# A change to a kernel

A Trainium2 kernel in Tile. Each change is traced through the code before it is run; then its result is given, and at the end why.

## The inputs

From the reference program:

~~~python
D_MODEL = 1024
BATCH = 1
SEQ = 512
DEPTH = 2
GRID_W = 64
CTX_LEN = 256
QBLK = 128
ROPE_THETA = 10000.0
NORM_EPS = 1e-6
N_BRANCH = 4
BRANCH_W = D_MODEL // 4
SGU_CHUNK = 128
SGU_GROUPS = 4
MLA_HEADS = 4
MLA_Q_RANK = D_MODEL // 4
MLA_KV_RANK = D_MODEL // 8
MLA_NOPE = 64
MLA_ROPE = 32
MLA_V = BRANCH_W // MLA_HEADS
CONV_W = 3
GQA_HEADS = 4
GQA_KV_HEADS = 2
GQA_HEAD_DIM = BRANCH_W // GQA_HEADS
N_GROUPS = 4
EXPERTS_PER_GROUP = 8
N_EXPERTS = N_GROUPS * EXPERTS_PER_GROUP
TOP_K = 2
D_EXPERT = D_MODEL // 4
MOE_BLK = 128
SPLIT_SIZES = (BRANCH_W, BRANCH_W,
               MLA_Q_RANK, MLA_KV_RANK, MLA_ROPE,
               BRANCH_W, BRANCH_W, BRANCH_W,
               GQA_HEADS * GQA_HEAD_DIM, GQA_KV_HEADS * GQA_HEAD_DIM, GQA_KV_HEADS * GQA_HEAD_DIM)
D_IN = sum(SPLIT_SIZES)
kernel_name = 'hybrid_gated_mixers_hmoe_dit'
_drawn_inputs = setup_inputs
def setup_inputs(seed: int = 0) -> dict:
    key = jax.random.key(seed)
    ks = iter(jax.random.split(key, 40))
    D = D_MODEL
    L = DEPTH
    def nrm(shape, scale):
        return jax.random.normal(next(ks), shape, jnp.float32) * scale
    def gain(shape):
        return 1.0 + nrm(shape, 0.02)
    return {
        'x': nrm((BATCH, SEQ, D), 1.0),
        'c': nrm((BATCH, D), 1.0),
        'ctx': nrm((BATCH, CTX_LEN, D), 1.0),
        'c_ctx': nrm((D,), 1.0),
        'w_ada': nrm((L, D, 6 * D), 0.5 * D ** -0.5),
        'b_ada': nrm((L, 6 * D), 0.02),
        'w_in': nrm((L, D, D_IN), D ** -0.5),
        'sgu_gain': gain((L, BRANCH_W)),
        'w_sgu': nrm((L, SGU_GROUPS, SGU_CHUNK, SGU_CHUNK), SGU_CHUNK ** -0.5),
        'b_sgu': gain((L, SGU_GROUPS, SGU_CHUNK)),
        'mla_q_gain': gain((L, MLA_Q_RANK)),
        'w_uq': nrm((L, MLA_Q_RANK, MLA_HEADS * (MLA_NOPE + MLA_ROPE)), MLA_Q_RANK ** -0.5),
        'mla_kv_gain': gain((L, MLA_KV_RANK)),
        'w_ukv': nrm((L, MLA_KV_RANK, MLA_HEADS * (MLA_NOPE + MLA_V)), MLA_KV_RANK ** -0.5),
        'w_conv': nrm((L, CONV_W, BRANCH_W), CONV_W ** -0.5),
        'gqa_q_gain': gain((L, GQA_HEAD_DIM)),
        'gqa_k_gain': gain((L, GQA_HEAD_DIM)),
        'w_gate': nrm((L, N_BRANCH, D, D), D ** -0.5),
        'b_gate': nrm((L, N_BRANCH, D), 0.02),
        'w_branch': nrm((L, N_BRANCH, BRANCH_W, D), BRANCH_W ** -0.5),
        'w_out': nrm((L, D, D), D ** -0.5),
        'w_group_router': nrm((L, D, N_GROUPS), D ** -0.5),
        'b_group_router': nrm((L, N_GROUPS), 0.01),
        'w_expert_router': nrm((L, D, N_EXPERTS), D ** -0.5),
        'b_expert_router': nrm((L, N_EXPERTS), 0.01),
        'w_expert_gate_up': nrm((L, N_EXPERTS, D, 2 * D_EXPERT), D ** -0.5),
        'w_expert_down': nrm((L, N_EXPERTS, D_EXPERT, D), D_EXPERT ** -0.5),
        'final_gain': gain((D,)),
    }
def setup_inputs(seed=0):
    import zlib
    import numpy as np
    out = dict(_drawn_inputs(seed))
    spreads = {}
    factors = {'ctx': 3.55,
     'sgu_gain': 8.0,
     'b_sgu': 7.095,
     'mla_q_gain': 8.0,
     'mla_kv_gain': 8.0,
     'gqa_q_gain': 8.0,
     'gqa_k_gain': 8.0,
     'b_gate': 8.0,
     'b_group_router': 5.569,
     'b_expert_router': 6.176,
     'final_gain': 3.12}
    for name, (base, spread) in spreads.items():
        noise = np.random.default_rng([zlib.crc32(name.encode()), seed]).standard_normal(out[name].shape)
        drawn = base * np.exp(spread * noise) if base else spread * noise
        out[name] = jnp.asarray(drawn.astype(out[name].dtype))
    for name, factor in factors.items():
        out[name] = (out[name] * factor).astype(out[name].dtype)
    return out
~~~

## The kernel

This version passes the check below. Parts that the changes do not touch are left out, as marked.

~~~python
import math
from contextlib import ExitStack
import concourse.bass as bass
import concourse.tile as tile
from concourse import mybir
from concourse._compat import with_exitstack
F32 = mybir.dt.float32
F32R = mybir.dt.float32r
F16 = mybir.dt.float16
I32 = mybir.dt.int32
U32 = mybir.dt.uint32
AF = mybir.ActivationFunctionType
# ... lines 13 to 15 left out
DRAM = bass.MemoryType.DRAM
D = 1024
P = 128
NCTX = 256
NLAT = 512
NTOK = 768
KT = D // P
EPS = 1e-6
NE = 32
# ... lines 25 to 27 left out
NSL = 64
FIRST = (0, 8, 16, 24, 1)
HEAVY = (12, 10)
RG = (4, 3)
RX = (4, 6)
@with_exitstack
def backbone(ctx: ExitStack, tc: tile.TileContext, x, c, ctx_in, c_ctx, w_ada, b_ada, w_in, sgu_gain, w_sgu,
# ... lines 35 to 38 left out
    in_order = set()
    class Engine:
        def __init__(self, e, name):
            self.e, self.name = e, name
        def __getattr__(self, op):
            f = getattr(self.e, op)
            def issue(*a, **k):
                ins = f(*a, **k)
# ... lines 47 to 50 left out
    V, S, T, G = (Engine(e, n) for e, n in ((nc.vector, "V"), (nc.scalar, "S"), (nc.tensor, "T"), (nc.gpsimd, "G")))
    dma = nc.sync.dma_start
    dmag = nc.gpsimd.dma_start
    def pool(name, side, bufs=1):
        return tc.tile_pool(name=name, bufs=bufs, side=side, reuse_waits="tile")
# ... lines 56 to 74 left out
    def faster(g, n):
        for j, _ in enumerate(g):
            if j % n == n - 1:
                yield
    def once(g):
        g()
        yield
    cst = ctx.enter_context(pool("cst", "left"))
    dram = ctx.enter_context(tc.tile_pool(name="dram", bufs=1, space=DRAM))
    def tap(name, ap):
        if dbg is not None and name in dbg:
# ... lines 86 to 95 stand in the diff
    V.memset(ones1, 1.0)
    onesm = cst.tile([P, 2, P], F32, name="onesm")
    V.memset(onesm[:, 0, :], 1.0 / 256)
    V.memset(onesm[:, 1, :], 1.0 / 128)
    epst = cst.tile([P, 1], F32, name="epst")
    V.memset(epst, EPS)
    trih = cst.tile([P, P], F16, name="trih")
    oneh = cst.tile([P, P], F16, name="oneh")
    V.memset(oneh, 1.0)
    ada_d = dram.tile([2, 2, 6 * D], F32, name="ada_d")
# ... lines 106 to 112 stand in the diff
    def split(hi, lo, src, scale=None, e=None):
        if scale is None:
            S.copy(hi, src)
            (e or V).tensor_tensor(out=lo, in0=src, in1=hi.bitcast(F32), op=ALU.subtract)
        else:
            S.mul(hi, src, scale)
            V.scalar_tensor_tensor(out=lo, in0=src, scalar=scale, in1=hi.bitcast(F32), op0=ALU.mult,
                                   op1=ALU.subtract)
    def mm3(o, l, r, first, last):
        T.matmul(o, l[1], r[0], start=first, stop=False)
        T.matmul(o, l[0], r[1], start=False, stop=False)
        T.matmul(o, l[0], r[0], start=False, stop=last)
    def rsqrt_steps(pl, src, n, scale, tag, rows=P, muls=()):
        r = pl.tile([P, rows], F32, tag=tag + "r", bufs=2 if rows < 8 else 1, name="rs_r")[:, 0:n]
        t = pl.tile([P, rows], F32, tag=tag + "t", bufs=2 if rows < 8 else 1, name="rs_t")[:, 0:n]
        S.activation(r, src, AF.Abs_reciprocal_sqrt, bias=epst, scale=float(scale))
        yield
        V.scalar_tensor_tensor(out=t, in0=src, scalar=EPS / scale, in1=r, op0=ALU.add, op1=ALU.mult)
        V.scalar_tensor_tensor(out=t, in0=t, scalar=-0.5 * scale, in1=r, op0=ALU.mult, op1=ALU.mult)
        for m in muls:
            V.tensor_tensor(out=m, in0=m, in1=r, op=ALU.mult)
        for m in muls or (r,):
            V.scalar_tensor_tensor(out=m, in0=t, scalar=1.5, in1=m, op0=ALU.add, op1=ALU.mult)
        yield r
# ... lines 137 to 148 left out
        S.activation(th, cr, AF.Tanh, scale=0.5)
        V.scalar_tensor_tensor(out=th, in0=th, scalar=1.0, in1=cr, op0=ALU.add, op1=ALU.mult)
        V.tensor_scalar(out=th, in0=th, scalar1=0.5, scalar2=None, op0=ALU.mult)
        pt = ps("ax")
# ... lines 153 to 171 left out
        pt = ps("ax")[:, 0:P]
# ... lines 173 to 180 left out
    def ada_group(l, g, pl, ps, tag, first=None):
# ... lines 182 to 193 left out
        V.tensor_tensor(out=a, in0=pa, in1=bt, op=ALU.add)
# ... lines 195 to 209 left out
    def norm_tile(pl, src, tag, jk):
        ss = pl.tile([P, 1], F32, tag=tag + "ss", bufs=2, name="ss")
        S.activation(jk, src, AF.Square, accum_out=ss)
        return rsqrt(pl, ss, 1, 1.0 / D, tag, 1)
    def norm_first(pl, ps, hnh, hnl, first):
        xT = pl.tile([P, KT, NTOK], F32, name="xT0")
# ... lines 216 to 221 left out
            xt = pl.tile([P, D], F32, tag="xn", bufs=2, name="xn")
# ... lines 223 to 229 left out
        for _ in range(5):
# ... lines 231 to 233 left out
        for _ in ag:
            pass
        for k in range(KT):
            for i, (c0, n) in ((1, CTXC), (0, LATC)):
                o, sc, sh = xT[:, k, c0:c0 + n], modT[0][:, i, 1, k:k + 1], modT[0][:, i, 0, k:k + 1]
                if k % 2:
                    S.activation(o, o, AF.Identity, bias=sh, scale=sc)
                else:
                    V.tensor_scalar(out=o, in0=o, scalar1=sc, scalar2=sh, op0=ALU.mult, op1=ALU.add)
            if k < 2:
                yield
            split(hnh[:, k, :], hnl[:, k, :], xT[:, k, :], e=G if k in (2, 5) else V)
        in_order.clear()
    def norm1(l, pl, ps, order, early, get, hnh, hnl):
        xn, hs_, rs = {}, {}, {}
        junk = pl.tile([P, D], F32, name="junk")
# ... lines 250 to 262 stand in the diff
            pt = ps()
            for a in range(2):
                for b in range(2):
                    k = 2 * k2 + a
                    T.transpose(pt[:, (2 * a + b) * P:(2 * a + b + 1) * P], xn[t + b][:, k * P:(k + 1) * P], ident)
            m = pl.tile([P, 2, 256], F32, tag="xm", bufs=3, name="xm")
            for a in range(2):
# ... lines 270 to 274 left out
                else:
                    S.activation(m[:, a, :], pt[:, 256 * a:256 * a + 256], AF.Identity, bias=sh, scale=sc)
            yield
            ks, cs = slice(2 * k2, 2 * k2 + 2), slice(t * P, t * P + 256)
            if k2 % 2:
                split(hnh[:, ks, cs], hnl[:, ks, cs], m)
            else:
                V.tensor_copy(hnh[:, ks, cs], m)
# ... lines 283 to 303 stand in the diff
                next(rs[t])
# ... lines 305 to 318 stand in the diff
    def mixer(l, sl, sr, get_hs, hs_done, first_raw=()):
        q0 = 0 if l == 0 else NCTX
        nq = NTOK - q0
        chq = [CTXC, LATC] if l == 0 else [LATC]
        cha = [CTXC, LATC]
        vt = vecT[l]
        hnp = ExitStack()
        hp = hnp.enter_context(pool(f"hn{l}", sl))
        hnh = hp.tile([P, KT, NTOK], F32R, name=f"hnh{l}")
        hnl = hp.tile([P, KT, NTOK], F32R, name=f"hnl{l}")
        ys, rings = ExitStack(), ExitStack()
        def open_right():
            yp = ys.enter_context(pool(f"y{l}", sr))
            yt = yp.tile([P, 2, 2, nq], F32, name=f"y_{l}")
# ... lines 333 to 336 left out
            w = rp.tile([P, 2048], F32, tag="raw", bufs=2, name="raw_in").rearrange("p (k f) -> p k f", k=KT)
            dma(w[:, :, 0:n], w_in[l, :, c0:c0 + n].rearrange("(k p) f -> p k f", p=P))
            return w
        def wtile(p_, m=P, bufs=2):
# ... lines 341 to 348 left out
        if l == 0:
            nf = norm_first(n1p, b, hnh, hnl, prepare(n1p, b))
# ... lines 351 to 393 left out
        order = [0, 256, 1184, 1440, 928, 1696, 512, 768, 1952]
        width = {768: 160}
        raws = dict(zip(order[2 * l:], first_raw))
# ... lines 397 to 440 left out
        ws = ap.tile([P, 4, P], F32, name="ws")
# ... lines 442 to 540 left out
        ws_ = [prep(job) for job in acj[:2 + 2 * l]]
# ... lines 542 to 571 left out
        def wk(n, tag, bufs=1, p_=tw):
            return p_.tile([P, 256 if tag == "mq0" else NLAT], F32, tag=tag, bufs=bufs, name=tag)[:, 0:n]
        def wpair(n, nm, p_=tp):
            return tuple(p_.tile([P, n], F32R, name=f"{nm}{x_}{l}") for x_ in "hl")
        def scaled(o, n, gain, tag, bufs):
            qg = wk(n, tag, bufs)
            S.activation(qg, o, AF.Copy, scale=gain)
            sq = wk(n, "sq", 2)
            S.activation(sq, o, AF.Square)
            return qg, sq
# ... lines 582 to 681 left out
        uqr = rp.tile([P, 2048], F32, tag="raw", bufs=2, name="raw_uq")
# ... lines 683 to 685 left out
        uqf = rp.tile([P, 2048], F32, tag="raw", bufs=2, name="uqf")[:, 0:1024]
# ... lines 687 to 699 left out
        for s_ in range(2):
# ... lines 701 to 766 left out
        pairs = [(lambda: gqa_pair(0), d_values, y32[3][:, 0, :]),
                 (lambda: gqa_pair(1), d_values, y32[3][:, 1, :]),
                 (lambda: mla_ready(0), b_values(0), y32[1][:, 0, :]),
                 (lambda: mla_ready(1), b_values(1), y32[1][:, 1, :])]
# ... lines 771 to 831 left out
        def units():
# ... lines 833 to 882 left out
        b = Banks(f"pg{l}", pj=3, pb=3, pa=1)
        gts, gw = ExitStack(), ExitStack()
        mp_ = gts.enter_context(pool(f"ms{l}", sr))
        npair = nq // 256
        mring = mp_.ring(npair * 8192)
        mf = [[mring.tile([P, 256], F32, name=f"mf{j}_{ft}_{l}") for ft in range(KT)] for j in range(npair)]
        ms = []
        mlo = [mp_.tile([P, KT, 256], F32R, tag=f"mlo{j}", bufs=1, name=f"mlo{j}_{l}") for j in range(npair)]
# ... lines 891 to 902 stand in the diff
        seq = [(bi, i, ft) for bi, i in enumerate((0, 2, 3, 1)) for ft in range(KT)]
        cur, ycs = {}, {}
        yr = {i: [y32[i][:, j, :] for j in range(2)] for i in (1, 3)}
        def gate_weights(n_):
            if n_ == len(seq):
                wr = gp.tile([P, 2048], F32, tag="raw", bufs=RG[l], name="raw_o").rearrange("p (k f) -> p k f", k=KT)
                dma(wr, w_out[l, :, 0:256].rearrange("(k p) f -> p k f", p=P))
                for k4 in range(2):
                    ks = slice(4 * k4, 4 * k4 + 4)
                    split(wA[0][:, ks, :], wA[1][:, ks, :], wr[:, ks, :])
# ... lines 913 to 917 left out
            if f == 0:
                wr = gp.tile([P, 2048], F32, tag="raw", bufs=RG[l], name="raw_g").rearrange("p (k f) -> p k f", k=KT)
                fs = slice(256 * f2, 256 * f2 + 256)
# ... lines 921 to 941 left out
        for n_, (bi, i, ft) in enumerate(seq):
# ... lines 943 to 980 left out
        for _ in ex:
# ... lines 982 to 989 left out
        for j in range(npair):
            raw_m.append(lambda: mring.tile([P, 2048], F32, name="raw_m"))
            raw_m.append(lambda j=j: mp_.tile([P, 2048], F32, tag=f"mlo{j}", bufs=1, name="raw_l"))
        raw_w = [lambda x_=x_: mp_.tile([P, 2048], F32, tag="woA" + x_, bufs=1, name="raw_a") for x_ in "hl"]
        return (ms, mlo, wA, y32, raw_m[:-2] + raw_w + raw_m[-2:]), done
    def post(l, sl, sr, mixed, ms_done, res_src):
        mh, ml, wA, y32, later = mixed
        t0 = 0 if l == 0 else 2
        nt = 6 - t0
        ntok = nt * P
        st = ExitStack()
        pp = st.enter_context(pool(f"post{l}", sl))
        hs = pp.tile([P, nt, D], F32, name=f"hs{l}")
        raws = {}
        rx = [pp.tile([P, 2048], F32, name=f"rx{j}_{l}") for j in range(RX[l])]
        lastp = ExitStack()
        slots_w = rx[3:] + rx[:3] + later + [lambda j=j: state["late"].tile([P, 2048], F32, name=f"late{j}_{l}")
                                             for j in range(4)]
        state = {}
        nh = HEAVY[l]
        units = [(p_,) for p_ in range(len(FIRST))]
        single = [(p_,) for p_ in range(len(FIRST), nh)]
        pairs = [(p_, p_ + 1) for p_ in range(nh, NE, 2)]
        a_ = 0
        for j, pr_ in enumerate(pairs):
            units.append(pr_)
            while a_ < len(single) and (a_ + 1) * len(pairs) <= (j + 1) * len(single):
                units.append(single[a_])
# ... lines 1018 to 1031 stand in the diff
            if callable(slots_w[s_]):
                slots_w[s_] = slots_w[s_]()
            r = slots_w[s_]
            raws[p_, i] = r.rearrange("p (k f) -> p k f", k=4 if i < 2 else 2)
            src = gu[512 * i:512 * i + 512, :] if i < 2 else dn
            dma(raws[p_, i], src.rearrange("(p k) f -> p k f", p=P))
        o, orr, rts = ExitStack(), ExitStack(), ExitStack()
        rr = rts.enter_context(pool(f"route{l}", sr))
        op = o.enter_context(pool(f"op{l}", sl))
        rp = orr.enter_context(pool(f"oring{l}", sr))
        b = Banks(f"po{l}", po=3, tr=2, r=1, rk=1, ix=1)
# ... lines 1043 to 1047 left out
        ws = [wA, wB, wA, wB]
# ... lines 1049 to 1053 left out
        yf = y32["t"].rearrange("p i j q -> p (i j q)")
# ... lines 1055 to 1080 left out
        def prefetch(n):
            for _ in range(n):
                if rest:
                    p_, i = rest.pop(0)
                    if p_ < len(FIRST):
                        load(p_, i, w_gu[l, FIRST[p_]], w_dn[l, FIRST[p_]])
                        continue
                    if p_ not in regs:
                        regs[p_] = nc.values_load(eid[0:1, p_:p_ + 1], engines=[mybir.EngineType.SP], min_val=0,
                                                  max_val=NE - 1)
                    load(p_, i, *(w[l, bass.ds(regs[p_], 1)].rearrange("o d f -> (o d) f") for w in (w_gu, w_dn)))
        prefetch(RX[l] - 3)
        lg = rr.tile([P, nt, 40], F32, name=f"lg{l}")
        V.memset(lg[:, :, 4:8], 0.0)
# ... lines 1095 to 1103 stand in the diff
        gm = rr.tile([P, nt], F32, name=f"gm{l}")
        half = nt // 2
        before = rr.tile([P, NE], F16, name=f"before{l}")
        V.memset(before, 0.0)
        Ms = []
        for a in range(2):
            Ms.append(rr.tile([P, half + 1, NE], F16, name=f"M{a}{l}"))
            V.memset(Ms[a][:, half, :], 0.0)
        pix = b("ix")[0:NE, 0:P]
        def first_hot(oh, mx, src, tag):
            sh = list(src.shape)
# ... lines 1115 to 1132 left out
        def route(a):
            ts = slice(a * half, (a + 1) * half)
# ... lines 1135 to 1151 left out
            second = first_hot(eh[:, 1], mx[:, 1], l2, "e")
# ... lines 1153 to 1158 left out
            for _ in second:
                yield
            V.tensor_tensor(out=oh4[:, 1], in0=ehg[1], in1=gb, op=ALU.mult)
            M = Ms[a]
            V.tensor_tensor(out=M[:, 0:half, :], in0=oh[:, 0], in1=oh[:, 1], op=ALU.add)
            yield
            pr = b("rk")[:, 0:(half + 1) * NE].rearrange("p (t e) -> p t e", e=NE)
            T.matmul(pr, oneh, before[:, None, :].to_broadcast([P, half + 1, NE]), start=True, stop=False)
            for t in range(half):
                T.matmul(pr[:, t + 1:half + 1, :], oneh, M[:, t:t + 1, :].to_broadcast([P, half - t, NE]), start=False,
                         stop=False)
# ... lines 1170 to 1176 stand in the diff
                V.tensor_tensor(out=t32[:, c_], in0=oh[:, c_], in1=pr[:, 0:half, :], op=ALU.mult)
            V.reduce_sum(rk[:, :, ts], t32, axis=AX.X)
            if a == 0:
                V.tensor_tensor(out=before, in0=M[:, 0, :], in1=M[:, 1, :], op=ALU.add)
                for t in range(2, half):
                    V.tensor_tensor(out=before, in0=before, in1=M[:, t, :], op=ALU.add)
            yield
            R_ = rr.tile([P, 2, half, P], F16, tag="R", bufs=1, name="R_")
            for c_ in range(2):
                V.tensor_tensor(out=R_[:, c_], in0=iot[:, None, :].to_broadcast([P, half, P]),
                                in1=rk[:, c_, ts, None].to_broadcast([P, half, P]), op=ALU.is_equal)
# ... lines 1188 to 1193 left out
            kr, kd, ec = (rr.tile([NE, n], F32, name=f"k{x_}{l}") for x_, n in (("r", NE), ("d", NE), ("c", 4)))
            V.tensor_tensor(out=kr, in0=pr[0:NE, half, :], in1=keyb, op=ALU.add)
            V.tensor_tensor(out=kd, in0=kr, in1=ident[0:NE, 0:NE], op=ALU.mult)
            V.reduce_sum(ec[:, 0:1], kd, axis=AX.X)
            V.tensor_scalar(out=kd, in0=kr, scalar1=ec[:, 0:1], scalar2=None, op0=ALU.is_gt)
            V.reduce_sum(rank, kd, axis=AX.X)
            V.tensor_scalar(out=perm, in0=iot[0:NE, 0:NE], scalar1=rank, scalar2=None, op0=ALU.is_equal)
            ps = rr.tile([NE, P], F32, name=f"pixs{l}")
# ... lines 1202 to 1213 stand in the diff
            cn = rr.tile([1, 4], F32, name=f"cn{l}")
            V.reduce_max(cn[:, 0:1], pe[:, NE:NE + nh], axis=AX.X)
            V.reduce_max(cn[:, 1:2], pe[:, NE + nh:2 * NE], axis=AX.X)
            V.tensor_scalar(out=cn[:, 0:1], in0=cn[:, 0:1], scalar1=-float(P), scalar2=0.0, op0=ALU.add, op1=ALU.max)
            V.tensor_scalar(out=cn[:, 1:2], in0=cn[:, 1:2], scalar1=-float(NSL), scalar2=0.0, op0=ALU.add, op1=ALU.max)
            V.tensor_tensor(out=cn[:, 2:3], in0=cn[:, 0:1], in1=cn[:, 1:2], op=ALU.add)
            V.tensor_copy(cni, cn[:, 2:3])
        def placed(pt, ps):
            T.matmul(pt[:, 0:nh], ps, perm[:, 0:nh], start=True, stop=True)
# ... lines 1223 to 1232 left out
        def choice_weights():
            vc = rr.tile([P, 2, nt], F32, name=f"vc{l}")
            l8 = rr.tile([P, nt, 8], F32, name=f"l8{l}")
            for a in range(2):
                ts = slice(a * half, (a + 1) * half)
# ... lines 1238 to 1245 left out
            pg = softmax_exp(lg[:, :, 0:4], gm, 4, f"gs{l}")
# ... lines 1247 to 1259 left out
        def router_sets():
# ... lines 1261 to 1269 left out
            for i in sets:
# ... lines 1271 to 1275 left out
                ts = tmp[:, 640:676]
# ... lines 1277 to 1281 left out
                ws = rp.tile([P, KT, 36], F32, name=f"wrs{i}_{l}")
# ... lines 1283 to 1298 left out
        def norm2(t, i):
# ... lines 1300 to 1315 left out
            for a in range(2):
                fs = slice(512 * a, 512 * a + 512)
# ... lines 1318 to 1321 left out
        order = [(qr, t) for qr in range(2) for t in range(nt)] + [(2, 0)]
# ... lines 1323 to 1325 left out
        early = {}
        def product(qr, t, ks):
            if 0 in ks:
                early[qr, t] = b("po")[:, 0:256]
            for k in ks:
                ts = slice(t % 2 * P, t % 2 * P + P)
# ... lines 1332 to 1335 left out
        for qr, t in order:
# ... lines 1337 to 1339 left out
            fs = slice(256 * qr, 256 * qr + 256)
# ... lines 1341 to 1362 left out
        state["late"] = lastp.enter_context(pool(f"late{l}", sl))
        wv = state["wv"] = state["late"].tile([P, 2, nt, NE], F32, name=f"wv{l}")
        in_order.add("V")
        for _ in route(1):
            pass
        in_order.clear()
        prefetch(len(slots_w) - len(thirds) + len(rest))
# ... lines 1370 to 1381 stand in the diff
        return R_
    def slots(pl, rk, vt_, wv, nt, b):
        pi, pw = b("ax")[:, 0:NE], b("h")[:, 0:NE]
        for c_ in range(2):
            for t in range(nt):
# ... lines 1387 to 1403 stand in the diff
        mp = mo.enter_context(pool(f"moe{l}", sr))
        b = Banks(f"pm{l}", tr=2, gu=2, h=1, y=1, ax=1)
        xgs = [yf[:, j * D:(j + 1) * D] for j in range(yf.shape[1] // D)]
        while len(xgs) < 3:
            xgs.append(mp.tile([P, D], F32, name=f"xg{len(xgs)}_{l}"))
            G.memset(xgs[-1], 0.0)
        def col(v, u):
            return v[:, column(u):column(u) + 1]
        def gather(xg, ig):
            G.indirect_dma_start(out=xg, out_offset=None, in_=hn_d[l],
                                 in_offset=bass.IndirectOffsetOnAxis(ap=ig, axis=0),
                                 bounds_check=ntok - 1, oob_is_err=False)
        def sides(u):
            return [(u[0], slice(0, P))] if len(u) == 1 else [(p_, slice(64 * h, 64 * h + 64)) for h, p_ in enumerate(u)]
        def transposed(xg):
            xT = mp.tile([P, KT, P], F32, tag="xT", bufs=2, name="xT")
# ... lines 1420 to 1426 left out
        def up(pg, xT, u, i):
            for k in range(4):
                for p_, rs_ in sides(u):
                    T.matmul(pg[rs_, :], xT[:, 4 * i + k, rs_], raws[p_, i][:, k, :], start=(i + k == 0),
                             stop=(i == 1 and k == 3))
        def hidden(pg):
            h = mp.tile([P, DE], F32, tag="h", bufs=2, name="h")
            S.activation(h, pg[:, 0:DE], AF.Tanh, scale=0.5)
            V.scalar_tensor_tensor(out=h, in0=h, scalar=1.0, in1=pg[:, 0:DE], op0=ALU.add, op1=ALU.mult)
            V.tensor_tensor(out=h, in0=pg[:, DE:2 * DE], in1=h, op=ALU.mult)
            return h
        def hidden_t(h):
            pt = b("h")[:, 0:DE]
            hk = h.rearrange("s (p k) -> s k p", k=2)
            for k in range(2):
                T.transpose(pt[:, k * P:(k + 1) * P], hk[:, k, :], ident)
            hT = mp.tile([P, 2, P], F32, tag="hT", bufs=2, name="hT")
            S.mul(hT, pt.rearrange("p (k q) -> p k q", k=2), 0.5)
            return hT
        def down(py, hT, u):
            for k in range(2):
                for a in range(2):
# ... lines 1449 to 1476 stand in the diff
            V.tensor_scalar(out=cap, in0=rank.to_broadcast([NE, P]), scalar1=nh - 0.5, scalar2=float(P - NSL),
                            op0=ALU.is_lt, op1=ALU.mult)
            V.tensor_scalar(out=cap, in0=cap, scalar1=float(NSL), scalar2=None, op0=ALU.add)
            pc = b("ax")[:, 0:NE]
            T.matmul(pc, cap, ident[0:NE, 0:NE], start=True, stop=True)
            ct = mp.tile([P, nt, NE], F32, name="ct")
            for c_ in range(2):
                V.scalar_tensor_tensor(out=ct, in0=vv[:, c_], scalar=0.0,
                                       in1=pc[:, None, :].to_broadcast([P, nt, NE]), op0=ALU.is_gt, op1=ALU.mult)
# ... lines 1486 to 1494 stand in the diff
                             w_dn[l, bass.ds(e, 1)].rearrange("o d f -> (o d) f"))
                    gather(xgs[0], igo)
                    xT = transposed(xgs[0])
                    pg = b("gu")
                    for i in range(2):
                        up(pg, xT, (0,), i)
# ... lines 1501 to 1509 stand in the diff
            pw = b("ax")[0:NE, 0:P]
            for c_ in range(2):
                for t in range(nt):
                    T.matmul(pw, wv[:, c_, t, :], hits(mp, rk, c_, t, "Rw", F32), start=(c_ == 0 and t == 0),
                             stop=(c_ == 1 and t == nt - 1))
            pws = mp.tile([NE, P], F32, name=f"pws{l}")
            S.copy(pws, pw)
# ... lines 1517 to 1522 stand in the diff
                extra["fg"] = rx[1][:, 0:D]
                dma(extra["fg"], bcast(final_gain, 0, D))
                return
            for i in range(2):
                extra["g1"].append(rx[0][:, i * D:(i + 1) * D])
                dma(extra["g1"][i], bcast(ada_d[0, i], 5 * D, D))
            extra["raw"] = [r.rearrange("p (k f) -> p k f", k=KT) for r in rx[1:3]]
            for i in range(2):
                dma(extra["raw"][i], w_in[1, :, 256 * i:256 * i + 256].rearrange("(k p) f -> p k f", p=P))
        def consumed(n):
            prefetch(n)
            before, used["n"] = used["n"], used["n"] + n
# ... lines 1535 to 1548 stand in the diff
                hT = hidden_t(h_prev)
# ... lines 1550 to 1588 stand in the diff
    if stop == "mix0":
        ms_done()
        return
    hs, w, st0, ro = post(0, "left", "right", ms, ms_done, first)
    extra = moe(0, "right", hs, ro, 6)
# ... lines 1594 to 1605 stand in the diff
        cb.close()
# ... lines 1607 to 1647 stand in the diff
    m[:, 256:384] = i[:, None] % 32 == i[None, :] % 32
# ... lines 1649 to 1654 stand in the diff
    m[:, 656:688], m[0:NE, 688], m[0:NE, 689] = key[None, :], key, np.arange(NE)
    def table(rot):
        nf = rot // 4
        fr = np.float32(10000.0) ** (-np.arange(nf, dtype=np.float32) / np.float32(nf))
        t = np.arange(NLAT)
        row, col = (t // 64).astype(np.float32), (t % 64).astype(np.float32)
        a = np.concatenate([row[:, None] * fr, col[:, None] * fr], -1)
        a = np.concatenate([np.zeros((NCTX, rot // 2), np.float32), a], 0)
        return np.cos(a).T.astype(np.float32), np.sin(a).T.astype(np.float32)
    r = np.ones((P, 4, NTOK), np.float32)
# ... lines 1665 to 1675 left out
def kernel(**inputs):
# ... lines 1677 to 1685 left out
    for name, a in given.items():
        a = _np.ascontiguousarray(a)
        arrays[f"in_{name}_dram"] = a
        args.append(nc.dram_tensor(f"in_{name}_dram", a.shape, _mybir.dt.from_np(a.dtype), kind="ExternalInput").ap())
    for i, (shape, dtype) in enumerate(_OUTS):
        dt = _mybir.dt.from_np(_np.dtype(dtype))
        args.append(nc.dram_tensor(f"out_{i}_dram", shape, dt, kind="ExternalOutput").ap())
# ... lines 1693 to 1697 left out
~~~

## The check

Each version is built for the chip and then run in the instruction-level simulator with its race detector on. The run must end, and the outputs must be finite and agree with the reference within bounds. A version can fail by a data race, a semaphore race, a deadlock, NaN or inf, wrong values, a read of memory that it has not written, or a refusal by the build. The simulator fills memory that was never written with NaN and refuses most reads of bytes that still belong to an earlier tile. Tile gives a tile its slot at its first write; tiles of one tag take their slots in the order in which the code first writes them, while other ready work may be reordered; a deadlock over slots is found when the kernel is built.

## Change 1, to the kernel above

~~~diff
--- before.py
+++ after.py
@@ -86,10 +86,10 @@
             dmag(dbg[name], ap)
     def bcast(src, off, n, parts=P):
         return bass.AP(tensor=src.tensor, offset=src.offset + off, ap=[[0, parts], [1, n]])
-    mats = cst.tile([P, 5 * P + 56], F32, name="mats")
+    mats = cst.tile([P, 5 * P + 60], F32, name="mats")
     ident, tri = mats[:, 0:128], mats[:, 128:256]
     dup, bd, iot = mats[:, 256:384], mats[:, 384:512], mats[:, 512:640]
-    tokid = mats[:, 640:646]
+    tokid = [[mats[:, 640:646], mats[:, 690:696]], [mats[:, 640:646], mats[:, 696:700]]]
     iot8m = mats[:, 648:656]
     keyb, keyc, eidc = mats[0:NE, 656:688], mats[0:NE, 688:689], mats[0:NE, 689:690]
     ones1 = cst.tile([P, P], F32, name="ones1")
@@ -106,7 +106,7 @@
     hs_d = dram.tile([NTOK, D], F32, name="hs_d")
     hn_d = [dram.tile([(NTOK, NLAT)[l], D], F32, name=f"hn_d{l}") for l in range(2)]
     yac_d = [dram.tile([2, P, 2, (NTOK, NLAT)[l]], F32, name=f"yac_d{l}") for l in range(2)]
-    y_d = [dram.tile([(NTOK, NLAT)[l], D], F32, name=f"y_d{l}") for l in range(2)]
+    y_d = [dram.tile([2 * (NTOK, NLAT)[l], D], F32, name=f"y_d{l}") for l in range(2)]
     sT = cst.tile([P, KT, 32], F32, name="sT")
     vecT = [cst.tile([P, 64], F32, name=f"vecT{l}") for l in range(2)]
     modT = [cst.tile([P, 2, 2, KT], F32, name=f"modT{l}") for l in range(2)]
@@ -250,13 +250,14 @@
         S.activation(junk[:, 0:1], epst, AF.Abs_reciprocal_sqrt)
         def summed(t):
             if t not in hs_:
-                hs_[t] = get(t)
+                hs_[t] = get(t, ps)
             ss = pl.tile([P, 1], F32, tag="n1ss", bufs=3, name="ss")
             S.activation(junk, hs_[t], AF.Square, accum_out=ss)
             rs[t] = rsqrt_steps(pl, ss, 1, 1.0 / D, "n1", 1)
         def scaled(t):
             r = next(rs[t])
-            xn[t] = pl.tile([P, D], F32, tag="xn", bufs=3, name="xn")
+            late_ = t in order[4:]
+            xn[t] = pl.tile([P, D], F32, tag="xc" if late_ else "xn", bufs=2 if late_ else 3, name="xn")
             V.tensor_scalar(out=xn[t], in0=hs_[t], scalar1=r, scalar2=None, op0=ALU.mult)
         def turned(t, k2):
             i = 1 if t < 2 else 0
@@ -283,21 +284,19 @@
                 V.tensor_tensor(out=hnl[:, ks, cs], in0=m, in1=hnh[:, ks, cs].bitcast(F32), op=ALU.subtract)
         in_order.update("VS")
         a, b_, c_, d_ = order[:4]
-        for t in order[:4]:
+        for t in (a, b_):
             early(t)
-        for t in order[4:]:
-            early(t)
-            hs_[t] = get(t, pl.tile([P, D], F32, name=f"hc{t}"), G)
-        for t in (a, b_):
             summed(t)
             next(rs[t])
         scaled(a)
         scaled(b_)
         ta, tb = ([turned(t, k2) for k2 in range(KT // 2)] for t in (a, c_))
-        for e in "A0 A1 A0 A2 A1 s2 A3 A2 r2 s3 A3 r3 x2 x3 B0 B1 B0 B2 B1 B3 B2 B3".split():
+        for e in "A0 e2 A1 A0 A2 A1 s2 A3 A2 r2 e3 A3 s3 r3 x2 x3 B0 B1 B0 B2 B1 B3 B2 B3".split():
             k, t = int(e[1]), order[int(e[1])]
             if e[0] in "AB":
                 next((ta if e[0] == "A" else tb)[k], None)
+            elif e[0] == "e":
+                early(t)
             elif e[0] == "s":
                 summed(t)
             elif e[0] == "r":
@@ -305,14 +304,13 @@
             else:
                 scaled(t)
         for t in order[4:]:
+            early(t)
             summed(t)
         for t in order[4:]:
             next(rs[t])
+            scaled(t)
         in_order.clear()
         yield
-        for t in order[4:]:
-            scaled(t)
-            yield
         for k2 in range(KT // 2):
             yield from turned(order[4], k2)
             yield
@@ -891,12 +889,6 @@
         wA = tuple(mp_.tile([P, KT, 256], F32R, tag="woA" + x_, bufs=1, name=f"woA{x_}{l}") for x_ in "hl")
         gp = gw.enter_context(pool(f"g{l}", sl))
         def extras():
-            if l == 0:
-                zero = gp.tile([P, 2048], F32, tag="raw", bufs=RG[l], name="zero")
-                G.memset(zero, 0.0)
-                for j in range(NTOK // 256):
-                    dma(y_d[0][256 * j:256 * j + 256, :].rearrange("(p a) f -> p (a f)", a=2), zero)
-                yield
             for a in ([(0, 1), (0, 2), (1, 0), (1, 1), (1, 2)] if l == 0 else []):
                 yield from ada_group(*a, gp, b, "raw")
         ex = extras()
@@ -1018,14 +1010,13 @@
                 a_ += 1
         units += single[a_:]
         nu = len(units)
-        nt_ = nu + len(pairs)
         def column(u):
             return u[0] if len(u) == 1 else nh + (u[0] - nh) // 2
         thirds = []
         for n_, u in enumerate(units):
-            thirds += [(p_, i) for i in range(2) for p_ in u]
-            if n_:
-                thirds += [(p_, 2) for p_ in units[n_ - 1]]
+            own = [(p_, 1) for p_ in u]
+            before_ = [(p_, 2) for p_ in units[n_ - 1]] if n_ else []
+            thirds += [(p_, 0) for p_ in u] + (before_ + own if n_ == nu - 1 else own + before_)
         thirds += [(p_, 2) for p_ in units[-1]]
         def load(p_, i, gu, dn):
             s_ = thirds.index((p_, i)) % len(slots_w)
@@ -1095,9 +1086,11 @@
         ss = rp.tile([P, nt, 4], F32, name=f"ss2{l}")
         w = pp.tile([P, 2, nt], F32, name=f"w_{l}")
         rk = pp.tile([P, 2, nt], F32, name=f"rk{l}")
-        vv = pp.tile([P, 2, nt, NE], F16, name=f"vv{l}")
+        vvs = pp.tile([P, nt * NE], F32, name=f"vv{l}")
+        vv = vvs.bitcast(F16).rearrange("p (c t e) -> p c t e", c=2, e=NE)
         cni = pp.tile([1, 1], I32, name=f"cni{l}")
-        ix = pp.tile([P, nt_], I32, name=f"ix{l}")
+        ix = pp.tile([P, nu], I32, name=f"ix{l}")
+        ig = pp.tile([P, nu], I32, name=f"ig{l}")
         ws_ = pp.tile([P, nu], F32, name=f"ws{l}")
         perm = pp.tile([NE, NE], F32, name=f"perm{l}")
         rank = pp.tile([NE, 1], F32, name=f"rank{l}")
@@ -1170,7 +1163,7 @@
             T.matmul(pr, trih, M, start=False, stop=True)
             for c_ in range(2):
                 V.tensor_tensor(out=vv[:, c_, ts], in0=oh[:, c_],
-                                in1=tokid[:, ts, None].to_broadcast([P, half, NE]), op=ALU.mult)
+                                in1=tokid[l][c_][:, ts, None].to_broadcast([P, half, NE]), op=ALU.mult)
             yield
             t32 = rr.tile([P, 2, half, NE], F32, tag="t32", bufs=1, name="t32")
             for c_ in range(2):
@@ -1202,12 +1195,9 @@
             V.tensor_copy(ps, pix)
             pt = b("tr")
             placed(pt, ps)
-            T.matmul(pt[:, nu:nt_], ps, perm[:, nh + 1::2], start=True, stop=True)
             pe = b("r")[0:1, 0:2 * NE]
             T.matmul(pe[:, 0:NE], eidc, perm, start=True, stop=True)
-            f = rr.tile([P, nt_], F32, name="idx_f")
-            V.tensor_scalar(out=f, in0=pt[:, 0:nt_], scalar1=0.0, scalar2=8192.0, op0=ALU.is_equal, op1=ALU.mult)
-            V.scalar_tensor_tensor(out=ix, in0=pt[:, 0:nt_], scalar=-1.0, in1=f, op0=ALU.add, op1=ALU.add)
+            indices(rr, pt[:, 0:nu], ntok, ig, ix)
             V.tensor_copy(eid, pe[:, 0:NE])
             V.tensor_tensor(out=ec[:, 1:2], in0=ec[:, 0:1], in1=keyc, op=ALU.subtract)
             T.matmul(pe[:, NE:2 * NE], ec[:, 1:2], perm, start=True, stop=True)
@@ -1370,12 +1360,19 @@
         choice_weights()
         rts.close()
         b.close()
-        return hs, w, st, (pp, raws, load, prefetch, rx, yf, ms_done, rk, vv, ix, cni, ws_, wv, lastp, units, column,
-                           placed, rank, nh)
+        return hs, w, st, (pp, raws, load, prefetch, rx, slots_w, yf, ms_done, rk, vv, vvs, ix, ig, cni, ws_, wv, lastp, units,
+                           column, placed, rank, nh)
     def spread(wv, vv, w, nt):
         for c_ in range(2):
             V.scalar_tensor_tensor(out=wv[:, c_], in0=vv[:, c_], scalar=0.0,
                                    in1=w[:, c_, :, None].to_broadcast([P, nt, NE]), op0=ALU.is_gt, op1=ALU.mult)
+    def indices(pl, v, ntok, ig, ix):
+        f = [pl.tile([P, v.shape[-1]], F32, tag=f"idx{j}", bufs=1, name="idx_f") for j in range(2)]
+        V.tensor_scalar(out=f[0], in0=v, scalar1=0.0, scalar2=8192.0, op0=ALU.is_equal, op1=ALU.mult)
+        V.scalar_tensor_tensor(out=f[0], in0=v, scalar=-1.0, in1=f[0], op0=ALU.add, op1=ALU.add)
+        V.tensor_scalar(out=f[1], in0=v, scalar1=float(ntok), scalar2=-float(ntok), op0=ALU.is_gt, op1=ALU.mult)
+        V.tensor_tensor(out=ig, in0=f[0], in1=f[1], op=ALU.add)
+        V.tensor_copy(ix, f[0])
     def hits(pl, rk, c_, t, tag, dt):
         R_ = pl.tile([P, P], dt, tag=tag, bufs=2, name="R_")
         V.tensor_scalar(out=R_, in0=iot, scalar1=rk[:, c_, t:t + 1], scalar2=None, op0=ALU.is_equal)
@@ -1387,17 +1384,14 @@
                 z = dict(start=(c_ == 0 and t == 0), stop=(c_ == 1 and t == nt - 1))
                 T.matmul(pi, hits(pl, rk, c_, t, "Ri", F16), vt_[:, c_, t, :], **z)
                 T.matmul(pw, hits(pl, rk, c_, t, "Rw", F32), wv[:, c_, t, :], **z)
-        f = pl.tile([P, NE], F32, tag="sf", bufs=1, name="idx_f")
-        V.tensor_scalar(out=f, in0=pi, scalar1=0.0, scalar2=8192.0, op0=ALU.is_equal, op1=ALU.mult)
-        V.scalar_tensor_tensor(out=f, in0=pi, scalar=-1.0, in1=f, op0=ALU.add, op1=ALU.add)
-        ix = pl.tile([P, NE], I32, tag="si", bufs=1, name="idx_i")
-        V.tensor_copy(ix, f)
+        ig, ix = (pl.tile([P, NE], I32, tag=f"si{j}", bufs=1, name="idx_i") for j in range(2))
+        indices(pl, pi, nt * P, ig, ix)
         ws = pl.tile([P, NE], F32, tag="sw", bufs=1, name="wso")
         S.copy(ws, pw)
-        return ix, ws
-    def moe(l, sr, hs, st, nt):
-        (pp, raws, load, prefetch, rx, yf, mixer_done, rk, vv, ix, cni, ws_, wv, lastp, units, column, placed, rank,
-         nh) = st
+        return ig, ix, ws
+    def moe(l, sr, hs, st, nt, final=None):
+        (pp, raws, load, prefetch, rx, slots_w, yf, mixer_done, rk, vv, vvs, ix, ig, cni, ws_, wv, lastp, units, column,
+         placed, rank, nh) = st
         ntok = nt * P
         nu = len(units)
         mo = ExitStack()
@@ -1449,28 +1443,28 @@
                     for p_, rs_ in sides(u):
                         T.matmul(py[rs_, 512 * a:512 * a + 512], hT[:, k, rs_], raws[p_, 2][:, k, 512 * a:512 * a + 512],
                                  start=k == 0, stop=k == 1)
-        def scatter(py, u, iss, w_):
+        written = []
+        def scatter(py, is_, w_):
             yo = mp.tile([P, D], F32, tag="yo", bufs=3, name="yo")
             if l:
                 V.scalar_tensor_tensor(out=yo, in0=py, scalar=w_, in1=extra["g1"][0], op0=ALU.mult, op1=ALU.mult)
             else:
                 S.activation(yo[:, 0:512], py[:, 0:512], AF.Copy, scale=w_)
                 V.tensor_scalar(out=yo[:, 512:1024], in0=py[:, 512:1024], scalar1=w_, scalar2=None, op0=ALU.mult)
-            for (_, rs_), is_ in zip(sides(u), iss):
-                G.indirect_dma_start(out=y_d[l], out_offset=bass.IndirectOffsetOnAxis(ap=is_, axis=0), in_=yo[rs_],
-                                     in_offset=None, bounds_check=ntok - 1, oob_is_err=False, compute_op=ALU.add)
+            ins = G.indirect_dma_start(out=y_d[l], out_offset=bass.IndirectOffsetOnAxis(ap=is_, axis=0), in_=yo,
+                                       in_offset=None, bounds_check=2 * ntok - 1, oob_is_err=False)
+            for o in written:
+                tc.declare_no_dep(ins.ins, o.ins, reason="a token's choice is in one slot")
+            written.append(ins)
         extra = {"g1": []}
         if l:
             extra["g1"].append(mp.tile([P, D], F32, name="g1"))
             dma(extra["g1"][0], bcast(ada_d[l, 0], 5 * D, D))
         for n_ in range(3):
-            gather(xgs[n_], col(ix, units[n_]))
-        if l:
-            for t in range(nt):
-                dma(y_d[1][t * P:(t + 1) * P, :], hs[:, t, :])
+            gather(xgs[n_], col(ig, units[n_]))
         more = nc.values_load(cni[0:1, 0:1], min_val=0, max_val=2 * ntok)
         rko = pp.tile([P, 2, nt], F32, name=f"rko{l}")
-        igo = pp.tile([P, 1], I32, name=f"igo{l}")
+        igo, iso = (pp.tile([P, 1], I32, name=f"{n_}{l}") for n_ in ("igo", "iso"))
         wgo = pp.tile([P, 1], F32, name=f"wgo{l}")
         with tc.If(more > 0):
             cap = mp.tile([NE, P], F32, name="cap")
@@ -1486,9 +1480,10 @@
                 V.reduce_sum(rko[:, c_, :], ct, axis=AX.X)
                 V.tensor_tensor(out=rko[:, c_, :], in0=rk[:, c_, :], in1=rko[:, c_, :], op=ALU.subtract)
             with tc.For_i(0, -(-(ntok - NSL) // P), 1):
-                ixo, wso = slots(mp, rko, vv, wv, nt, b)
+                ino, ixo, wso = slots(mp, rko, vv, wv, nt, b)
                 with tc.For_i(0, NE, 1) as e:
-                    V.tensor_copy(igo, ixo[:, bass.ds(e, 1)])
+                    V.tensor_copy(igo, ino[:, bass.ds(e, 1)])
+                    V.tensor_copy(iso, ixo[:, bass.ds(e, 1)])
                     V.tensor_copy(wgo, wso[:, bass.ds(e, 1)])
                     for i in range(3):
                         load(0, i, w_gu[l, bass.ds(e, 1)].rearrange("o d f -> (o d) f"),
@@ -1501,9 +1496,10 @@
                     hT = hidden_t(hidden(pg))
                     py = b("y", D)
                     down(py, hT, (0,))
-                    scatter(py, (0,), (igo,), wgo)
+                    scatter(py, iso, wgo)
+                    written.clear()
                 V.tensor_scalar(out=rko, in0=rko, scalar1=-float(P), scalar2=None, op0=ALU.add)
-            gather(xgs[0], col(ix, units[0]))
+            gather(xgs[0], col(ig, units[0]))
             for i in range(3):
                 load(0, i, w_gu[l, FIRST[0]], w_dn[l, FIRST[0]])
         def place_weights():
@@ -1517,6 +1513,21 @@
             pt = b("ax")
             placed(pt, pws)
             S.copy(ws_, pt[:, 0:nu])
+        tiles = (0, 1, 2, 3) if l else (2, 3, 4, 5, 0, 1)
+        nearby = 4 if l else 2
+        def y_load(t, yt):
+            dma(yt.rearrange("p (c f) -> p c f", c=2),
+                y_d[l].rearrange("(c r) f -> r c f", c=2)[t * P:(t + 1) * P])
+            return yt
+        def z(t, yt, part=None):
+            y0, y1 = yt[:, 0:D], yt[:, D:2 * D]
+            if part != 1:
+                V.tensor_tensor(out=y0, in0=y0, in1=y1, op=ALU.add)
+            if part == 0:
+                return
+            if l == 0:
+                V.tensor_tensor(out=y0, in0=y0, in1=extra["g1"][1 if t < 2 else 0], op=ALU.mult)
+            V.tensor_tensor(out=hs[:, t, :], in0=hs[:, t, :], in1=y0, op=ALU.add)
         used = {"n": 0}
         def later_loads():
             if l:
@@ -1535,14 +1546,13 @@
             if before < 3 * NE - 10 <= used["n"]:
                 later_loads()
         xT = transposed(xgs[0])
-        gather(xgs[0], col(ix, units[3]))
+        gather(xgs[0], col(ig, units[3]))
         h_prev = None
-        for n_ in range(nu + 1):
-            u = units[n_] if n_ < nu else None
-            if u:
-                pg = b("gu")
-                up(pg, xT, u, 0)
-                consumed(len(u))
+        end = {}
+        for n_, u in enumerate(units):
+            pg = b("gu")
+            up(pg, xT, u, 0)
+            consumed(len(u))
             if n_ == 0:
                 place_weights()
             if h_prev is not None:
@@ -1550,39 +1560,71 @@
             if n_ + 1 < nu:
                 xT_n = transposed(xgs[(n_ + 1) % 3])
                 if n_ + 4 < nu:
-                    gather(xgs[(n_ + 4) % 3], col(ix, units[n_ + 4]))
-            if u:
+                    gather(xgs[(n_ + 4) % 3], col(ig, units[n_ + 4]))
+            def second():
                 up(pg, xT, u, 1)
                 consumed(len(u))
-                h_new = hidden(pg)
-            if h_prev is not None:
-                v = units[n_ - 1]
-                py = b("y", D)
-                down(py, hT, v)
-                consumed(len(v))
-                second = nu + column(v) - nh
-                scatter(py, v, (col(ix, v),) if len(v) == 1 else (col(ix, v)[0:NSL], ix[0:NSL, second:second + 1]),
-                        col(ws_, v))
+                return hidden(pg)
+            def before():
+                if h_prev is not None:
+                    v = units[n_ - 1]
+                    py = b("y", D)
+                    down(py, hT, v)
+                    consumed(len(v))
+                    scatter(py, col(ix, v), col(ws_, v))
+            if n_ < nu - 1:
+                h_new = second()
+                before()
+            else:
+                before()
+                h_new = second()
             h_prev = h_new
             xT = xT_n
+        in_order.update("VS")
+        yt = {}
+        free = [s_ for s_ in slots_w if all(s_ is not r for r in rx)]
+        for t in tiles[:nearby]:
+            yt[t] = y_load(t, free.pop(0))
+        hT = hidden_t(h_prev)
+        u = units[-1]
+        py = b("y", D)
+        down(py, hT, u)
+        ro = pp.tile([P, nt], F32, name=f"ro{l}")
+        for t in range(nt):
+            V.tensor_scalar(out=ro[:, t:t + 1], in0=col(ig, u), scalar1=-float(P * t), scalar2=None, op0=ALU.add)
+        z(tiles[0], yt[tiles[0]], 0)
+        ends = [rx[3][:, j * D:(j + 1) * D] for j in range(2)]
+        for a in range(2):
+            fs = slice(512 * a, 512 * a + 512)
+            V.tensor_tensor(out=ends[0][:, fs], in0=py[:, fs], in1=extra["g1"][0][:, fs], op=ALU.mult)
+            if l == 0:
+                S.copy(ends[1][:, fs], py[:, fs])
+        z(tiles[0], yt[tiles[0]], 1)
+        def plus(t, ps):
+            e = 1 if l == 0 and t < 2 else 0
+            if l == 0 and t == 0:
+                V.tensor_tensor(out=ends[1], in0=ends[1], in1=extra["g1"][1], op=ALU.mult)
+            sel = vvs[:, 0:P]
+            V.tensor_scalar(out=sel, in0=iot, scalar1=ro[:, t:t + 1], scalar2=col(ws_, u), op0=ALU.is_equal, op1=ALU.mult)
+            pt = []
+            for a in range(2):
+                pt.append(ps())
+                T.matmul(pt[a], sel, ends[e][:, 512 * a:512 * a + 512], start=True, stop=True)
+            for a in range(2):
+                fs = slice(512 * a, 512 * a + 512)
+                V.tensor_tensor(out=hs[:, t, fs], in0=hs[:, t, fs], in1=pt[a], op=ALU.add)
+        if l == 0:
+            z(tiles[1], yt[tiles[1]])
+            in_order.clear()
+        else:
+            final(tiles, lambda: b("gu"), lambda t: t == tiles[0] or z(t, yt[t]), plus, hs, extra["fg"], yt)
+            in_order.clear()
         mo.close()
         lastp.close()
         mixer_done()
         b.close()
+        extra.update(y_load=y_load, z=z, plus=plus)
         return extra
-    def combine(hs, cp, g1, order):
-        yl = {}
-        for t in order:
-            yl[t] = cp.tile([P, D], F32, tag="y", bufs=6, name="y")
-            dma(yl[t], y_d[0][t * P:(t + 1) * P, :])
-        def early(t):
-            e = V if t == order[0] else G
-            e.tensor_tensor(out=yl[t], in0=yl[t], in1=g1[1 if t < 2 else 0], op=ALU.mult)
-        def get(t, h=None, e=V):
-            h = hs[:, t, :] if h is None else h
-            e.tensor_tensor(out=h, in0=hs[:, t, :], in1=yl[t], op=ALU.add)
-            return h
-        return early, get
     def first(t):
         return ctx_in[0, t * P:(t + 1) * P, :] if t < 2 else x[0, (t - 2) * P:(t - 1) * P, :]
     ms, ms_done = mixer(0, "left", "right", None, lambda: None)
@@ -1594,12 +1636,15 @@
     cb = ExitStack()
     cp0 = cb.enter_context(pool("cb0", "left"))
     def hidden_state():
-        early, get0 = combine(hs, cp0, extra["g1"], (2, 3, 4, 5, 0, 1))
-        def get(t, h=None, e=V):
-            h = get0(t, h, e)
+        yt = {t: extra["y_load"](t, cp0.tile([P, 2048], F32, tag="y", bufs=4, name="y")) for t in (4, 5, 0, 1)}
+        def early(t):
+            if t in yt:
+                extra["z"](t, yt[t])
+        def get(t, ps):
+            extra["plus"](t, ps)
             if t >= 2:
-                dma(hs_d[t * P:(t + 1) * P, :], h)
-            return h
+                dma(hs_d[t * P:(t + 1) * P, :], hs[:, t, :])
+            return hs[:, t, :]
         return early, get
     def left_done():
         tap("hs0", hs)
@@ -1607,41 +1652,38 @@
         st0.close()
     ms, ms_done = mixer(1, "right", "left", hidden_state, left_done, extra["raw"])
     hs1, w, st1, ro = post(1, "right", "left", ms, ms_done, lambda t: hs_d[t * P:(t + 1) * P, :])
-    extra = moe(1, "left", hs1, ro, 4)
-    with pool("cb1", "right") as cp:
-        fg = extra["fg"]
-        yl = {}
-        for t in range(4):
-            yl[t] = cp.tile([P, D], F32, name=f"yl{t}")
-            dma(yl[t], y_d[1][t * P:(t + 1) * P, :])
-        ss = cp.tile([P, 4], F32, name="ssf")
-        S.activation(ss[:, 0:1], epst, AF.Abs_reciprocal_sqrt, bias=epst)
-        def finish(t):
-            h, o = yl[t], cp.tile([P, D], F32, name=f"o{t}")
-            S.activation(o, h, AF.Square, accum_out=ss[:, t:t + 1])
-            st = rsqrt_steps(cp, ss[:, t:t + 1], 1, 1.0 / D, "nf", 1)
-            next(st)
-            yield
-            r = next(st)
-            for a in range(1 + t // 3):
-                n = D // (1 + t // 3)
-                fs = slice(a * n, (a + 1) * n)
-                V.scalar_tensor_tensor(out=o[:, fs], in0=h[:, fs], scalar=r, in1=fg[:, fs], op0=ALU.mult, op1=ALU.mult)
-                dma(out[0, t * P:(t + 1) * P, fs], o[:, fs])
-        in_order.update("VSG")
-        before = None
-        for t in range(4):
-            f = finish(t)
-            next(f)
-            if before is not None:
-                next(before, None)
-            before = f
-        next(before, None)
-        in_order.clear()
+    def final(tiles, ps, early, plus, h, fg, yt):
+        with pool("cb1", "right") as cp:
+            ss = cp.tile([P, 4], F32, name="ssf")
+            S.activation(ss[:, 0:1], epst, AF.Abs_reciprocal_sqrt, bias=epst)
+            def finish(t):
+                early(t)
+                plus(t, ps)
+                o = yt[t][:, D:2 * D]
+                S.activation(o, h[:, t, :], AF.Square, accum_out=ss[:, t:t + 1])
+                st = rsqrt_steps(cp, ss[:, t:t + 1], 1, 1.0 / D, "nf", 1)
+                next(st)
+                yield
+                r = next(st)
+                for a in range(1 + t // 3):
+                    n = D // (1 + t // 3)
+                    fs = slice(a * n, (a + 1) * n)
+                    V.scalar_tensor_tensor(out=o[:, fs], in0=h[:, t, fs], scalar=r, in1=fg[:, fs], op0=ALU.mult,
+                                           op1=ALU.mult)
+                    dma(out[0, t * P:(t + 1) * P, fs], o[:, fs])
+            before = None
+            for t in tiles:
+                f = finish(t)
+                next(f)
+                if before is not None:
+                    next(before, None)
+                before = f
+            next(before, None)
+    moe(1, "left", hs1, ro, 4, final)
     st1.close()
 def _constants():
     import numpy as np
-    m = np.zeros((P, 5 * P + 56), np.float32)
+    m = np.zeros((P, 5 * P + 60), np.float32)
     i = np.arange(P)
     m[:, 0:128] = np.eye(P)
     m[:, 128:256] = i[:, None] < i[None, :]
@@ -1649,6 +1691,7 @@
     m[:, 384:512] = (i[:, None] // 64 == i[None, :] // 64) / 64.0
     m[:, 512:640] = i[None, :]
     m[:, 640:646] = i[:, None] + 128 * np.arange(6)[None, :] + 1
+    m[:, 690:696], m[:, 696:700] = m[:, 640:646] + NTOK, m[:, 640:644] + NLAT
     m[:, 648:656] = np.arange(8)[None, :] - 8
     key = -np.arange(NE) / 64.0
     key[list(FIRST)] += 4096.0 * np.arange(len(FIRST), 0, -1)
~~~

### Trace

**Step 1. The hunks, in order.**
- `mats` grows by 4 columns. `tokid` becomes a table by layer and choice, with columns 690:700 for choice values.
- `y_d[l]` doubles to `2 * N` rows.
- `norm1`: `get(t, ps)`, tag `xc` with 2 bufs, the `hc` tiles go, and the event string is reordered.
- `extras`: the zero tile and its DMAs into `y_d[0]` go.
- `thirds` is reordered, and the shared second-half index columns go.
- `vvs` is F32 with an F16 view `vv`. `ix` and `ig` are both `[P, nu]`.
- `indices` makes the scatter index `ix` and the gather index `ig`.
- `scatter` becomes one plain indirect write of 128 rows, with `declare_no_dep` between scatters.
- The preload of `hs` into `y_d[1]` goes.
- The overflow loop gains `iso`.
- `y_load`, `z`, `plus`, `ends` and `final` are added. The unit loop stops at `nu`.

**Step 2. Constants.** The width is 640+60 = 700. Columns 690:696 hold `m[:, 640:646] + 768` and 696:700 hold `m[:, 640:644] + 512`. Layer 0 uses 6 columns and layer 1 uses 4. The largest value is 768+768 = 1536, and fp16 holds integers to 2048 exactly, so the fp16 matmuls carry it intact. `eidc` at column 689 does not overlap 690.

**Step 3. `indices`.** With v=0, f0 = 8192-1 = 8191 and f1 = 0. Both indices are 8191, above `2 * ntok - 1` (1535 or 1023) and above `ntok - 1`, so both are dropped. With v=769 in layer 0, f0 = 768 and f1 = -768, so `ix`=768 and `ig`=0: the second choice of token 0. With v=768, `is_gt` against 768 is false, and both are 767. The row split is exact.

**Step 4. `vvs`.** The size is nt*32 F32, which is nt*64 F16, equal to 2*nt*32. `sel = vvs[:, 0:P]` needs 128 F32; layer 1 has exactly 128 and layer 0 has 192. The last use of `vv` is in the overflow block, before `plus`. Both names cover one tile, so the overwrite is tracked.

**Step 5. Which unit is last?** Layer 0 has nh=12, singles 5..11 (7) and 10 pairs. The `while` test `(a_ + 1) * 10 <= (j + 1) * 7` at j=9 admits the seventh single, so `units[-1]` is `(11,)`. Layer 1 has nh=10, 5 singles and 11 pairs. At j=10 the test is 55 <= 55, so `units[-1]` is `(9,)`. Both are single units of up to 128 rows, so `col(ig, u)` and `col(ws_, u)` have the right shape.

**Step 6. Weight slots.** In layer 0, `slots_w` has 4+8+4 = 16 entries and `thirds` has 96. The last unit's thirds and the preceding pair's third ones fill indices 91..95, slots 11..15. `ends` takes `rx[3]`, slot 0, whose last load is index 80. `free` gives slots 4 and 5, indices 84 and 85, which are consumed by then. Layer 1 has 6+6+4 = 16; free slots 6..9 carry at most index 89, which belongs to an earlier part of the pair work. `load` replaces the callables before then. `extra["fg"]` is in `rx[1]`, separate from `rx[3]`. The order of consumption also agrees: `before_ + own` for the last unit matches `before()` ahead of `second()`.

**Step 7. Space in `norm1`.** Two `hc` tiles of 4 KiB go and two `xc` of 4 KiB come. `cp0` goes from 6*4 = 24 KiB to 4*8 = 32 KiB. The total cannot be formed from the printed lines.

**Step 8. Scatter against scatter.** Each token and choice has its own row, and each choice sits in one expert slot, so writes within one layer do not meet. The old add needed ordering because an accumulate reads and then writes; a plain write to distinct rows does not. Whether the later `y_load` still waits for every scatter rests on the dependency tracker, since only scatter-to-scatter pairs are declared free. The overflow loop calls `written.clear()`, so a scatter outside it does not name one inside.

**Step 9. Who writes the rows that `y_load` reads?** `y_load` reads all of them: `y_d[l].rearrange("(c r) f -> r c f", c=2)[t * P:(t + 1) * P]`, 128 tokens by both halves, for every t in `tiles` (layer 0: tiles 2, 3 in the loop and 4, 5, 0, 1 in `hidden_state`). The printed writers are the `scatter` calls. Run the loop:
- n_=0: `h_prev` is None, so `before()` does nothing.
- n_=1: `before()` scatters `units[0]`.
- n_=10: it scatters `units[9]`.
- n_=nu-1: it scatters `units[nu-2]`.

The old loop ran to `nu` and scattered the last unit in the extra trip. The new one does not. After it stand `hT = hidden_t(h_prev)` and `down(py, hT, u)`, and the result goes into `ends`, never into `y_d`.

**Step 10. Does anything else fill those rows?** The overflow scatter handles only choices past an expert's capacity. The `zero` DMAs for layer 0 are deleted, and so is `dma(y_d[1][...], hs[:, t, :])` for layer 1. The new tile has twice the rows, and no printed line initialises it. So each row belonging to a within-capacity choice of the expert at rank 11 (layer 0) or 9 (layer 1) stays unwritten. The average load is 1536/32 = 48 choices in layer 0, and ranks are by count behind the five fixed experts, so rank 11 of 32 is very likely not empty.

**Step 11. What happens to them?** In `z`, `V.tensor_tensor(out=y0, in0=y0, in1=y1, op=ALU.add)` adds both halves with no mask. For a token whose second choice went to the last unit, y1 is the NaN fill, so y0 becomes NaN, then `g1` multiplies it and it is added to `hs[:, t, :]`. `plus` adds the last unit's true contribution on top and cannot remove a NaN. Adding onto a row presumed zero was valid only with the deleted fill.

**Step 12. Remaining places.** `plus` multiplies `sel` by `ends`, finite for every slot since `xgs` rows start defined. `final` is defined before the call to `moe(1, ...)`. `ro` from the I32 `ig` is an ordinary converting read. `vvs`, `ws_`, `rx` and `ro` live in `pp`, closed only by `st0.close()` after the norm. None of these removes the finding.

**Step 13. Weighing.** The unwritten rows are met on every schedule, first in layer 0's `z(tiles[0], ...)` or a following tile. Missed ordering after `declare_no_dep` is only possible. The read goes by DMA within the bounds of a live DRAM tile, so the fault should show as NaN arising in the sums rather than as a refused stale read. The forecast is NaN, with a reported unwritten read as the nearest alternative.

Verdict before the run: it produces NaN or inf (chance of passing: 17 in 100).

### Result

The version produced NaN or inf.

~~~text
NonfiniteError: y_d0_77 has 6144 nan elements, 2.34375%
~~~

## Trying a fix

Steps 9 to 11 found this: `y_d0_77` is layer 0's `y_d[0]`. 6144 is 6 rows of 1024, and 2.34375% makes the read 262144 elements, one `y_load` of 256 rows. The last unit's within-capacity rows need zeros before that read; its index column names exactly them.

~~~diff
--- before.py
+++ after.py
@@ -1549,5 +1549,8 @@
         gather(xgs[0], col(ig, units[3]))
         h_prev = None
-        end = {}
+        zero = mp.tile([P, D], F32, tag="yo", bufs=3, name="zero")
+        V.memset(zero, 0.0)
+        G.indirect_dma_start(out=y_d[l], out_offset=bass.IndirectOffsetOnAxis(ap=col(ix, units[-1]), axis=0), in_=zero,
+                             in_offset=None, bounds_check=2 * ntok - 1, oob_is_err=False)
         for n_, u in enumerate(units):
             pg = b("gu")
~~~

Every choice row is now written once: by a unit's `scatter`, by the overflow loop, or by this zero write for the last unit, in both layers. `plus` still supplies that unit's contribution. The write borrows the `yo` ring, so no space is added, and it stays outside `written`, so Tile orders it with the scatters. The remaining risks are what the NaN hid: ordering of `y_load` behind scatters declared free of each other, and the new closing code. Chance of passing: 77 in 100.

The patched version passed the check.

The pass bears out the cause. The patch cures it in both layers: the last unit's rows hold zeros before `y_load`, though the patched version was not run on a chip. Left out of `written`, the zero write is also ordered against later scatters to other rows, which is more order than those rows need. The patch also takes out `end = {}`, which no printed line uses. No other printed place shows the slip.

## Why change 1 failed

The rule is in the code: `z` adds both choice halves of every token, so each row that `y_load` reads has to be written first. That unwritten memory reads as NaN comes from the stated check. Before the change, the `zero` DMAs and the `hs` copy filled the rows, and the extra trip scattered the last unit.

A chip would be harmed too: by the code, whatever those DRAM rows held would be added into the hidden state. That is not run.

The trace in hindsight. The forecast was right. Steps 9 and 10 decided it: the last unit is never scattered and the fills are gone.

Step 13 is likely wrong in "NaN arising in the sums": the message names the DRAM operand, with a count that fits one `y_load`, so the NaN was likely reported at that load, before `z` added anything. Step 10's "very likely not empty" is now borne out, with six choices in one block of 128 tokens by both halves.

Step 6's slot totals rest on left-out lines of `raw_m`. Step 4's "last use of `vv`" rests on an unprinted call of `spread`, and step 12's "start defined" on the unprinted history of `yf`.

The patched version still has step 7's space and step 8's `declare_no_dep`. It passed, which settles the space for the build but no ordering on a chip.

To carry over. When a change deletes the initial fill of a DRAM buffer, list every row that the unmasked readers load and find its writer, above all for a last unit that was moved out of the scatter loop.
